# A change to a kernel

A Trainium2 kernel in raw Bass. Each change is traced through the code before it is run; then its result is given, and at the end why.

## The inputs

From the reference program:

~~~python
D_MODEL = 1024
BATCH = 1
SEQ = 1024
DEPTH = 2
GRID_W = 64
CTX_LEN = 256
EPS = 1e-6
NEG = -1e30
Q_BLOCK = 128
ROPE_DIM = 64
ROPE_THETA = 10000.0
A_HEADS = 8
A_KV_HEADS = 2
A_HEAD_DIM = ROPE_DIM
A_WINDOW = 128
B_HEADS = 4
B_HEAD_DIM = ROPE_DIM
C_HEADS = 4
C_Q_RANK = 256
C_KV_RANK = 128
C_NOPE_DIM = 128
C_ROPE_DIM = ROPE_DIM
C_V_DIM = 128
D_HEADS = 8
D_HEAD_DIM = 64
D_WIN_ROWS = 8
D_WIN_COLS = 16
MIX_EVEN = A_HEADS * A_HEAD_DIM + B_HEADS * 2 * B_HEAD_DIM
MIX_ODD = C_HEADS * C_V_DIM + D_HEADS * D_HEAD_DIM
EVEN_SPLITS = (A_HEADS * A_HEAD_DIM, A_KV_HEADS * A_HEAD_DIM, A_KV_HEADS * A_HEAD_DIM, B_HEADS * 2 * B_HEAD_DIM, B_HEADS * 2 * B_HEAD_DIM, B_HEADS * 2 * B_HEAD_DIM, MIX_EVEN)
ODD_SPLITS = (C_Q_RANK, C_KV_RANK, C_ROPE_DIM, D_HEADS * D_HEAD_DIM, D_HEADS * D_HEAD_DIM, D_HEADS * D_HEAD_DIM, MIX_ODD)
IN_EVEN = sum(EVEN_SPLITS)
IN_ODD = sum(ODD_SPLITS)
DEPTH_2 = 1
PLE_DIM = 256
HEAD_DIM = 64
ATTN_WIDTH = D_MODEL // 2
SSM_GROUP = 16
def setup_inputs(seed=0):
    out = dict(first_inputs(seed))
    for name, value in second_inputs(seed + 1).items():
        if name != "x":
            out[name + "_2"] = value
    return out
def setup_inputs(seed=0):
    import zlib
    import numpy as np
    out = dict(_drawn_inputs(seed))
    spreads = {}
    factors = {'ev_norm_g': 8.0,
     'ev_b_ada': 3.395,
     'ev_a_sink': 8.0,
     'ev_b_lambda': 8.0,
     'ev_b_subln_g': 8.0,
     'od_norm_g': 8.0,
     'od_b_ada': 4.978,
     'od_c_q_norm_g': 8.0,
     'od_c_kv_norm_g': 8.0,
     'od_d_rpb': 8.0,
     'final_norm_g': 3.056,
     'mix_norm_2': 8.0,
     'q_norm_2': 8.0,
     'k_norm_2': 8.0,
     'lambda_re_2': 64.0,
     'lambda_im_2': 55.016,
     'log_dt_2': 57.976,
     'b_re_2': 64.0,
     'b_im_2': 64.0,
     'c_re_2': 64.0,
     'c_im_2': 64.0,
     'b_glu_2': 40.836,
     'ple_norm_2': 64.0,
     'p_2': 2.893,
     'w_ple_gate_2': 4.329,
     'w_ple_proj_2': 2.895}
    for name, (base, spread) in spreads.items():
        noise = np.random.default_rng([zlib.crc32(name.encode()), seed]).standard_normal(out[name].shape)
        drawn = base * np.exp(spread * noise) if base else spread * noise
        out[name] = jnp.asarray(drawn.astype(out[name].dtype))
    for name, factor in factors.items():
        out[name] = (out[name] * factor).astype(out[name].dtype)
    return out
~~~

## The kernel

This version passes the check below. Parts that the changes do not touch are left out, as marked.

~~~python
import math
from contextlib import ExitStack
import numpy as np
import concourse.bass as bass
from concourse import mybir
F32 = mybir.dt.float32
ACT = mybir.ActivationFunctionType
ALU = mybir.AluOpType
AX_X = mybir.AxisListType.X
P = 128
D = 1024
KC = D // P
S = 1024
L = 256
NT = S // P
NTC = (S + L) // P
EPS = 1e-6
MASKED = -3e30
HD = 64
# ... lines 20 to 60 left out
    }
class Ring:
    def __init__(self, tensor, banks, full, drained):
        self.tensor, self.banks, self.full, self.drained = tensor, banks, full, drained
        self.side, self.count, self.total = [], [], {"act": 0, "dve": 0}
    def new(self, side):
        self.total[side] += 1
        self.side.append(side)
        self.count.append(self.total[side])
        return len(self.side) - 1
    def bank(self, f):
        return self.tensor[:, self.banks[f % len(self.banks)], :]
    def wait_free(self, eng, f):
        if f >= len(self.banks):
            self.wait_drained(eng, f - len(self.banks))
    def wait_full(self, eng, f):
        eng.wait_ge(self.full, f + 1)
    def wait_drained(self, eng, f):
        eng.wait_ge(self.drained[self.side[f]], self.count[f])
    def written(self, ins):
        ins.then_inc(self.full, 1)
    def consumed(self, ins, f):
        ins.then_inc(self.drained[self.side[f]], 1)
def build(nc, io, out):
    x, ctx_in = io["x"][0], io["ctx"][0]
    ctx = ExitStack()
    with ctx:
        def sb(name, n, dt=F32):
            return ctx.enter_context(nc.sbuf_tensor(name, [P, n], dt))
        def sem(name):
            return ctx.enter_context(nc.semaphore(name))
        dram = lambda name, shape: nc.dram_tensor(name, shape, F32, kind="Internal").ap()
# ... lines 93 to 95 left out
        y_window = dram("y_window", [P, 4, S + L])
        inverse_window = dram("inverse_window", [8, S + L])
# ... lines 98 to 113 left out
        RQ = sb("RQ", 16384)
        RW = sb("RW", 2 * 4096)
        RP = sb("RP", 7168)
        RX = sb("RX", 3 * 1024)
# ... lines 118 to 127 left out
        hT3 = hT[:, :].rearrange("p (k t) -> p k t", k=KC)
# ... lines 129 to 134 left out
        psum = ctx.enter_context(nc.psum_tensor("psum", [P, 8, 512], F32))
        HALVES = ("window", "grid", "dilated")
        ACROSS = ('window', 'grid', 'dilated')
        divided = [0]
        main = Ring(psum, [0, 1, 2, 3, 4], sem("main_full"), {"act": sem("main_read_act"), "dve": sem("main_read_dve")})
        turn = Ring(psum, [5, 6], sem("turn_full"), {"act": sem("turn_read_act"), "dve": sem("turn_read_dve")})
        early = Ring(psum, [7], sem("first_modulation_full"), {"dve": sem("first_modulation_read"), "act": sem("first_modulation_copied")})
        s_first = sem("conditions_loaded")
        s_scale = sem("first_scales_ready")
# ... lines 144 to 153 left out
        s_w = [sem(f"weights{i}_loaded") for i in range(6)]
# ... lines 155 to 173 left out
        s_tables = sem("bias_tables_ready")
# ... lines 175 to 180 stand in the diff
        s_scaled = sem("columns_scaled")
# ... lines 182 to 252 left out
        weights = []
        slot_weights = [[] for _ in range(6)]
        def new_weights(src, k, ncols, slot=None):
            if slot is None:
                slot = (len(slot_weights[0]) + len(slot_weights[1])) % 2
            before = slot_weights[slot][-1] if slot_weights[slot] else None
            weights.append({"src": src, "k": k, "c": ncols, "last": None, "slot": slot, "loads": 1,
                            "before": before, "nth": len(slot_weights[slot])})
            slot_weights[slot].append(len(weights) - 1)
            return len(weights) - 1
        def kview(ap):
            return ap.rearrange("(k p) c -> p k c", p=P)
        def w_buf(n):
            w = weights[n]
            o, home = (w["slot"] % 2 * 4096, RW) if w["slot"] < 2 else ((w["slot"] - 2) * 4096, RQ)
            return home[:, o:o + w["k"] * w["c"]].rearrange("p (k c) -> p k c", k=w["k"])
        def wait_weights(eng, n):
            eng.wait_ge(s_w[weights[n]["slot"]], 16 * weights[n]["loads"] * (weights[n]["nth"] + 1))
# ... lines 271 to 295 left out
        def plan_groups(tiles, gain, modulated, by_columns=False):
# ... lines 297 to 299 left out
                g = {"tiles": tiles[at:at + n], "first": xn_count[0] + at, "after": None, "gain": gain, "mod": modulated,
                     "j": 1 if tiles[at] >= NT else 0, "by_columns": by_columns, "fills": [None] * KC, "planned": 0, "side": None}
# ... lines 302 to 304 left out
        def planned(schedule):
            at = {}
            for place, g, n in schedule:
                at.setdefault(place, []).extend((g, k) for k in range(g["planned"], g["planned"] + n))
                g["planned"] += n
            return at
# ... lines 311 to 314 left out
                    xn_group.extend(g["fills"][-1] for _ in g["tiles"])
        def plan_norm(tiles, gain, modulated):
            gs = plan_groups(tiles, gain, modulated)
            jobs = planned([(0, gs[0], KC)])[0]
            number_turns(jobs)
            r = {"kind": "norm", "tiles": [{"t": t, "x": new_x(), "rq": new_rms(), "xn": xn_count[0] + i}
                                           for i, t in enumerate(tiles)], "groups": gs, "jobs": jobs}
            xn_count[0] += len(tiles)
            return r
        def new_stage(f):
            stage_fill.append(f)
            return len(stage_fill) - 1
        def plan_proj(src, k, ncols, kind, tiles, dst, side="dve", turns=0, lhs=None, gain=None, y=None, turned_by=None,
                      back=False, hooks=None, jobs={}, needs={}):
            n = new_weights(src, k, ncols)
            r = {"kind": kind, "w": n, "dst": dst, "turns": turns, "lhs": lhs or "h", "gain": gain, "y": y, "tiles": [],
                 "back": back}
            for at, t in enumerate(tiles):
                j = {"t": t, "m": main.new(side), "hook": None, "jobs": jobs.get(at, []), "needs": needs.get(at)}
                if hooks and t in hooks:
                    j["hook"] = hooks[t]
                    number_hook(hooks[t])
                number_turns(j["jobs"])
                if turns:
                    who = turned_by or "act"
                    if who == "both":
                        who = "act" if t % 2 else "dve"
                    j["f"] = turn.new(who)
                    j["st"] = new_stage(j["f"])
                if kind in ("latent_in", "qknorm"):
                    j["rq"] = new_rms()
                r["tiles"].append(j)
                weights[n]["last"] = j["m"]
            return r
        seven_slabs = [0]
        row_pairs = [0]
        def new_slab(n, pieces):
            seven_slabs[0] += 1
            return {"n": n, "w": w_buf(n), "pieces": pieces, "ready": 4 * seven_slabs[0]}
# ... lines 354 to 394 left out
        def plan_seven(kind, src, tiles, dst, plain, pieces, sums_at, first_at, y=None, gain=None, back=False, turned_by=None, ahead=(),
# ... lines 396 to 399 left out
            r = {"kind": kind, "w": n, "dst": dst, "turns": turns, "lhs": "h", "gain": gain, "y": y, "tiles": [], "back": back,
                 "plain": [], "seven": [], "slab": new_slab(n, pieces), "first_at": first_at, "ahead": ahead}
# ... lines 402 to 415 left out
                r["tiles"].append(j)
# ... lines 417 to 432 left out
                r["tiles"] += [a, b]
            if kind == "gate":
                y_free[first:] = [(s_stage, j["st"] + 1) for j in r["tiles"]]
# ... lines 436 to 446 stand in the diff
                block = [w_buf(n)[:, :, 256 * b + P * j:256 * b + P * j + P] for j in range(2)]
                at = 2048 * (row_pairs[0] % 2)
                view = sums_at[:, at:at + 2048].rearrange("p (i k t) -> p i k t", i=4, k=4)
                r["rows"].append(new_rows(None, *block, [view[:, j] for j in range(4)]))
                r["rows"][-1]["n"] = n
            def new_load(b, blocks, tok):
                gated_count[0] += 1
                y_free.append((s_gated, gated_count[0]))
                r["loads"].append({"g": len(y_free) - 1, "ready": gated_count[0], "y": y[:, b:b + blocks, tok], "blocks": blocks,
                                   "inverse": [inverse[2 * b + lane:2 * b + 2 * blocks:2, tok] for lane in range(2)]})
                return r["loads"][-1]
            r["context_loads"] = [new_load(b, 2, slice(S, S + L)) for b in (0, 2) if context]
            for g in range(2):
                for b in range(2):
                    q = new_quad(r["columns"][g], r["rows"][b])
                    q["halves"] = [(2 * b + j, g, new_load(2 * b + j, 1, slice(512 * g, 512 * g + 512))) for j in (1, 0)]
                    weights[n]["last"] = q["p3"]
                    r["quads"].append(q)
            r["gated"] = gated_count[0]
            return r
# ... lines 467 to 474 left out
        def plan_direct(src, k, blocks, ntok, dst, rhs="h"):
# ... lines 476 to 485 left out
        def plan_pairs(kind, pairs, scale, asides=()):
# ... lines 487 to 512 left out
                        u["turns"].append({"ring": turn, "c": chunk_count[0], "tiles": tiles[:8], "halves": halves, "f": halves[1],
                                           "end": chunk_count[0] + 2, "home": 0})
                        chunk_count[0] += 2
                    u["turns"].append({"ring": turn, "c": chunk_count[0], "tiles": tiles[-2:], "f": turn.new("act"),
                                       "end": chunk_count[0] + 2, "home": 1})
# ... lines 518 to 521 left out
                        u["turns"].append({"ring": ring, "tiles": tiles[at:at + w], "end": chunk_count[0] + 2,
                                           "home": RP[:, 5120 + P * at:5120 + P * (at + w)] if at < 16 else RS[:, 1536:2048]})
# ... lines 524 to 527 left out
                    ch = {"ring": turn, "c": chunk_count[0], "tiles": tiles[cuts[c]:cuts[c + 1]], "end": chunk_count[0] + 1}
# ... lines 529 to 549 left out
            def ask(nxt, at, every):
                if todo and at % every == 2:
                    a = todo[0]
                    nxt["aside"] = (a, plan_ada_chunk(a))
# ... lines 554 to 559 stand in the diff
                def number_piece(at, c):
# ... lines 561 to 565 left out
                        number_piece(at, c)
# ... lines 567 to 574 stand in the diff
                    for ch in (u["turns"][0], u["turns"][2], u["turns"][1]):
# ... lines 576 to 596 left out
        def plan_out_pairs(w_out, tiles, yT, src, dst, kind, gain, modulated, schedule, pieces, sums_at):
            ws = [new_weights(kview(w_out[:, 512 * j:512 * j + 512]), KC, 512) for j in range(2)]
            gs = plan_groups(tiles, gain, modulated, kind == "gated")
            for g in gs[1:] if kind == "gated" else ():
                g["side"] = "act"
            r = {"kind": kind, "w": ws, "yT": yT, "src": src, "dst": dst, "tiles": [], "groups": gs, "gated_here": False,
                 "jobs": planned([(place, gs[g], n) for place, g, n in schedule]), "pairs_out": [],
                 "slabs": [new_slab(n, p) for n, p in zip(ws, pieces)]}
            for i, t in enumerate(tiles):
                r["tiles"].append({"t": t, "m": [None, None], "x": new_x(), "xn": xn_count[0] + i, "rq": None, "rq2": None, "at": i,
                                   "turned": None})
            def turn_later(i):
                r["tiles"][i]["turned"] = turn.new("act")
# ... lines 610 to 616 left out
                pair = {"at": p, "tiles": r["tiles"][2 * p:2 * p + 2], "quads": [None, None]}
                r["pairs_out"].append(pair)
                for name in ("rq", "rq2") if kind == "final" else ("rq",):
                    for j in pair["tiles"]:
# ... lines 621 to 626 left out
                        for i, j in enumerate(pair["tiles"]):
# ... lines 628 to 640 left out
        stages = []
        with_ctx, tokens = list(range(NTC)), list(range(NT))
# ... lines 643 to 647 left out
        for q in range(4):
            n = new_weights(shift_and_scale[:, :, :, q, :], KC, 512, slot=2 + q)
            weights[n]["loads"] = 2
            even_cols["w"].append(n)
            even_cols["steps"].append({"n": n, "fill": early.new("dve" if q else "act"), "turned": early.new("dve")})
        stages += [even_cols, plan_norm(with_ctx, 0, True)]
        first_norm, gs = stages[-1], stages[-1]["groups"]
        gs[1]["side"] = "act"
        def plan_first(src, tiles, dst):
            n = new_weights(src, KC, 512)
            r = {"kind": "rope", "w": n, "dst": dst, "turns": 4, "lhs": "h", "gain": None, "back": False}
            jobs = planned([(t, gs[1], 2) for t in range(4)] + [(4, gs[2], 3), (5, gs[2], 3), (6, gs[2], 2)])
            now = {3: [0], 4: [1], 5: [2, 3], 6: [4, 5], 7: [6], 8: [7], 9: [8]}
            r["tiles"] = [{"t": t, "m": main.new("dve"), "hook": None, "jobs": jobs.get(t, []), "now": now.get(t, []),
                           "needs": {4: gs[1], 8: gs[2]}.get(t)} for t in tiles]
            for j in r["tiles"]:
                if j["t"] < 4:
                    number_turns(j["jobs"])
                for i in j["now"] + ([9] if j["t"] == 9 else []):
                    r["tiles"][i]["f"] = turn.new("act")
                    r["tiles"][i]["st"] = new_stage(r["tiles"][i]["f"])
                if j["t"] >= 4:
                    number_turns(j["jobs"])
            weights[n]["last"] = r["tiles"][-1]["m"]
            return r
        we = io["ev_w_in"][0]
# ... lines 674 to 688 left out
            return local + [{"at": at, "k0": S, "w": L, "add": None}], tiles
        pairs = []
# ... lines 691 to 700 left out
        pairs = []
# ... lines 702 to 708 left out
        stages += [plan_seven(kind, kview(we[:, 768 + 512 * j:1280 + 512 * j]), with_ctx, dst_j, (2, 0, 0)[j], homes[j % 2],
                              RP[:, 0:4096], RQ[:, 15360:15616], turned_by="act",
                              ahead=pairs[:2] if kind == "copy" else (), ahead_sums=RP[:, 5120:7168])
                   for j, (kind, dst_j) in enumerate((("rope", qbT), ("rope", kbT), ("copy", vb)))]
        att_diff = plan_pairs("diff", pairs, HD ** -0.5, [odd_cols])
        stages.append(att_diff)
        yT = q_view(0, 8, 1280)
# ... lines 716 to 722 stand in the diff
        def out_sums_at(y):
            def at(p):
                v = hT3[:, :, S:S + L] if p == 1 else y[:, :, 256 * (p - 2):256 * (p - 1)]
# ... lines 726 to 735 left out
        qnT, knT, vm, kpT = q_view(0, 4, 1024), q_view(4096, 4, 1280), q_view(9216, 10, 512), RQ[:, 14336:15616]
        qpT = RX[:, 0:2048].rearrange("p (a b) -> p a b", a=2)
        cqT = RP[:, 0:2048].rearrange("p (a b) -> p a b", a=2)
        ckvT = RP[:, 2048:3328].rearrange("p (a b) -> p a b", a=1)
        gs = out_even["groups"]
        turns_odd = planned([(i, gs[2], 2 if i == 0 else 1) for i in range(7)])
        stages.append(plan_proj(kview(wo[:, 0:448]), KC, 448, "latent_in", with_ctx, (cqT, ckvT, kpT), turns=4,
                                jobs=turns_odd, needs={0: gs[1], 8: gs[2]}))
        wqb = io["od_c_w_qb"][0]
        wkvb = io["od_c_w_kvb"][0]
        stages.append(plan_direct(kview(wqb), 2, [192 * h for h in range(4)], S, qnT, rhs="cq"))
        stages.append(plan_proj(kview(wqb), 2, 768, "rope_part", tokens, qpT, turns=2, lhs="cq"))
        stages.append(plan_direct(kview(wkvb), 1, [256 * h for h in range(4)], S + L, knT, rhs="ckv"))
        stages.append(plan_proj(kview(wkvb), 1, 1024, "copy", with_ctx, vm, side="act", lhs="ckv"))
        pairs = []
        for t in tokens:
            for hp in range(2):
                pairs.append({"t": t, "hp": hp, "first": hp == 0, "last": hp == 1, "pieces": full_pieces(0, S + L),
                              "key_tiles": list(range(NTC)),
# ... lines 755 to 761 left out
        columns = [[RQ[:, 9216 + 1024 * i:10240 + 1024 * i] for i in range(4)],
# ... lines 763 to 775 left out
        pairs = []
# ... lines 777 to 786 left out
        at = lambda home, *cs: [home[:, c:c + 1024] for c in cs]
        columns = [at(RX, 0, 1024) + at(RQ, 12288, 13312), at(RQ, 14336, 8192, 9216, 11264)]
# ... lines 789 to 796 left out
        gs = out_odd["groups"]
# ... lines 798 to 815 left out
        pairs = []
# ... lines 817 to 845 left out
        for _ in range(4):
            ssm["send"].append((main.new("dve"), main.new("dve")))
            plan_gate()
        for _ in range(4):
# ... lines 850 to 855 left out
        for _ in range(4):
# ... lines 857 to 870 left out
        gs = stages[-1]["groups"]
        out_mix = stages[-1]
        ple = {"kind": "ple", "w": [], "tiles": [], "pairs_ple": [], "slabs": [], "order": []}
# ... lines 874 to 878 left out
        ple["tiles"] = [{"t": t, "x": new_x(), "fg": [None, None], "fp": [None, None], "jobs": [[], []]} for t in tokens]
        for p in range(4):
            pair = {"at": p, "tiles": ple["tiles"][2 * p:2 * p + 2], "quads": [None, None]}
# ... lines 882 to 886 left out
                    for i, j in enumerate(pair["tiles"]):
# ... lines 888 to 895 left out
                        pair["tiles"][i]["fp"][c] = main.new("dve")
# ... lines 897 to 901 left out
        for i, st in enumerate(stages):
# ... lines 903 to 910 left out
            if i < out_even["tiles"][0]["x"]:
# ... lines 912 to 950 left out
                    for j in s["tiles"]:
# ... lines 952 to 965 left out
        last_norm = all_stages[1]["tiles"][-1]["xn"]
# ... lines 967 to 979 left out
            v = RP[:, at:at + P * len(ch["tiles"])].rearrange("p (i q) -> p i q", q=P)
# ... lines 981 to 998 left out
        def normed_out(g, k, src):
            t0, n = g["tiles"][0] * P, len(g["tiles"]) * P
            if not g["by_columns"] or t0 >= S:
# ... lines 1002 to 1007 stand in the diff
        end_turned = RP[:, 0:4096].rearrange("p (r j n) -> p r j n", r=16, j=2)
# ... lines 1009 to 1043 left out
        def _(sp):
            row = lambda ap, n: ap.rearrange("(a n) -> a n", a=1).broadcast_to([P, n])
            for n in range(n_weights):
                w = weights[n]
                if w["before"] is not None:
                    (early if w["before"] in even_cols["w"] else main).wait_full(sp, weights[w["before"]]["last"])
# ... lines 1050 to 1056 left out
                if n == even_cols["w"][1]:
                    sp.dma_start(w_buf(f)[:, 0:4, :], weights[f]["src"][:, 0:4, :]).then_inc(s_half, 16)
                if n == even_cols["w"][3]:
                    sp.dma_start(w_buf(f)[:, 4:KC, :], weights[f]["src"][:, 4:KC, :]).then_inc(s_w[weights[f]["slot"]], 16)
# ... lines 1061 to 1070 left out
                j = ple["tiles"][i]
# ... lines 1072 to 1075 left out
                sp.wait_ge(s_final[r], 32 * len(range(r, len(ple["tiles"]), 4)))
# ... lines 1077 to 1092 left out
                    turn.wait_full(gp, out_mix["tiles"][i - 3]["turned"])
# ... lines 1094 to 1119 left out
                    for j in st["tiles"]:
# ... lines 1121 to 1153 left out
                        gp.wait_ge(s_xn, out_odd["tiles"][-1]["xn"] + 1)
# ... lines 1155 to 1186 left out
                        gp.tensor_scalar(slots[:, 2 * (u["at"] % 3):2 * (u["at"] % 3) + 2, u["w"]],
                                         sink[:, 2 * u["hp"]:2 * u["hp"] + 2], 1.0, None, ALU.mult).then_inc(s_sink, 1)
# ... lines 1189 to 1252 left out
                    for j in st["tiles"]:
# ... lines 1254 to 1278 left out
                    ts = st["tiles"]
# ... lines 1280 to 1353 left out
                    load_y_and_gate(out_mix["tiles"][0])
                    gp.dma_start(p_nat, io["p_2"][0, 0].rearrange("(t p) c -> p t c", p=P)).then_inc(s_p, 16)
                    store_gate(st["gates"][12])
                    for j in out_mix["tiles"][1:3]:
# ... lines 1358 to 1362 left out
                    ts = st["tiles"]
                    for i, j in enumerate(ts):
                        if i < 4:
                            gp.wait_ge(s_xn, out_mix["tiles"][4 + i]["xn"] + 1)
# ... lines 1367 to 1370 left out
        def _(pe):
            def lhs_of(kind, t, k):
                if kind == "h":
                    return hT3[:, k, t * P:(t + 1) * P]
                if kind == "h8":
                    return hT3[:, k, t:S:8]
                return (cqT if kind == "cq" else ckvT)[:, k, t * P:(t + 1) * P]
            def wait_group(g):
                turn.wait_drained(pe, g["fills"][-1])
                turn.wait_drained(pe, g["fills"][-2])
            def turn_groups(jobs):
                for g, k in jobs:
                    if k == 0:
                        pe.wait_ge(s_xn, g["first"] + len(g["tiles"]))
                    f = g["fills"][k]
                    turn.wait_free(pe, f)
                    for i in range(len(g["tiles"])):
                        last = pe.transpose(turn.bank(f)[:, i * P:(i + 1) * P],
                                            xn_slot(g["first"] + i)[:, k * P:(k + 1) * P], ident[:, :])
                    turn.written(last)
# ... lines 1391 to 1399 left out
            def turn_stage(st, j):
                pe.wait_ge(s_stage, j["st"] + 1)
                turn.wait_free(pe, j["f"])
                for i in range(first_column(st["kind"], j["t"]) // P, st["turns"]):
                    last = pe.transpose(turn.bank(j["f"])[:, i * P:(i + 1) * P],
                                        stage_slot(j["st"])[:, i * P:(i + 1) * P], ident[:, :])
                turn.written(last)
# ... lines 1407 to 1433 left out
                    last = pe.transpose(turn.bank(f)[:, b * P:(b + 1) * P], y_tile(j["at"])[:, P * b:P * b + P], ident[:, :])
# ... lines 1435 to 1511 left out
            def idle_products(n):
                for _ in range(n):
                    pe.matmul(turn.bank(1), idle_zeros[:, 0:P], idle_zeros, start=True, stop=True)
# ... lines 1515 to 1534 left out
            def first_projection(st):
# ... lines 1536 to 1548 left out
                for j in st["tiles"][:4]:
                    main.wait_free(pe, j["m"])
                for kk in range(6):
                    if kk == 4:
                        wait_weights(pe, n)
                    turn.wait_drained(pe, g0["fills"][kk])
# ... lines 1555 to 1563 left out
                turn.wait_drained(pe, g0["fills"][6])
                turn.wait_drained(pe, g0["fills"][7])
                for j in st["tiles"]:
                    if j["t"] < 4:
                        product(j, 6)
                        main.written(product(j, 7))
                        turn_groups(j["jobs"])
                    else:
                        if j["needs"]:
                            wait_group(j["needs"])
                        main.wait_free(pe, j["m"])
                        for kk in range(KC):
                            last = product(j, kk)
                        main.written(last)
                    for i in j["now"]:
                        turn_stage(st, st["tiles"][i])
                    if j["t"] >= 4:
                        turn_groups(j["jobs"])
            pe.wait_ge(s_zeros, 1)
            idle_products(6)
            pe.wait_ge(s_first, 16 * 3)
            main.wait_free(pe, f_cond)
            main.written(pe.transpose(main.bank(f_cond)[:, 0:16], cond_rows, ident[0:16, 0:16]))
            idle_products(4)
            for si, st in enumerate(stages):
                k = st["kind"]
                if k in ("ada", "norm"):
                    continue
# ... lines 1592 to 1595 left out
                elif k in ("gated", "final", "plain"):
# ... lines 1597 to 1608 left out
                    for pair in st.get("pairs_out", []):
                        if pair["at"] == (0 if k == "final" else 1):
                            settle()
                        for c in range(2):
# ... lines 1613 to 1634 left out
                            for i, j in enumerate(pair["tiles"]):
# ... lines 1636 to 1641 left out
                                else:
                                    yT = [st["yT"][:, kk, j["t"] * P:(j["t"] + 1) * P] for kk in range(KC)]
# ... lines 1644 to 1656 left out
                elif k == "crossed":
# ... lines 1658 to 1668 left out
                    later += [(main, st["context"][2]), (main, st["quads"][-1]["p3"])]
# ... lines 1670 to 1676 stand in the diff
                                             start=kk == 0, stop=kk == KC - 1)
                        main.written(last)
# ... lines 1679 to 1703 left out
                elif k in PROJ:
# ... lines 1705 to 1707 left out
                    for j in st["plain"] if "seven" in st else st["tiles"]:
                        f = j["m"]
                        if j["needs"]:
                            wait_group(j["needs"])
                        main.wait_free(pe, f)
                        kn = weights[n]["k"]
                        for kk in range(kn):
# ... lines 1715 to 1721 left out
                            nc_ = int(np.prod(w.shape[1:]))
                            last = pe.matmul(main.bank(f)[:, c0:c0 + nc_], lhs_of(st["lhs"], j["t"], kk), w,
                                             start=kk == 0, stop=kk == kn - 1)
                        main.written(last)
                        if j["hook"]:
                            ssm_hook(j["hook"])
                        if unturned is not None:
                            turn_stage(*unturned)
# ... lines 1730 to 1764 left out
                    if st["turns"]:
                        fs = [(turn, j["f"]) for j in st["tiles"][-2:]] + [(main, st["tiles"][-1]["m"])]
                    else:
                        fs = [(main, st["tiles"][-1]["m"])]
                    if k == "copy":
                        copied += fs
                    else:
                        later += fs
                elif k in PAIRS:
                    pending += later
# ... lines 1775 to 1824 left out
                    def turn_back(u):
                        pe.wait_ge(s_ot, u["g"] + 1)
                        main.wait_free(pe, u["back"])
                        main.written(pe.transpose(main.bank(u["back"])[:, 0:P], pair_out(u["g"]), ident[:, :]))
                    if k == "diff":
                        for i, u in enumerate(ps):
# ... lines 1831 to 1835 left out
                                pair_values(ps[i - 1], slice(None))
# ... lines 1837 to 1842 stand in the diff
                    if k in HALVES:
# ... lines 1844 to 2145 left out
        def _(dve):
            made, latest = {}, [None]
            def sig(ins, s, first=0):
                made[s.name] = made.get(s.name, first) + 1
                ins.then_inc(s, 1)
                latest[0] = (s, made[s.name])
# ... lines 2152 to 2157 left out
            def mark(s):
                fence()
                sig(dve.memset(dummy[:, 0:1], 0.0), s)
            def drained(ring, ins, f):
                sig(ins, ring.drained["dve"])
            tt, ts, stt = dve.tensor_tensor, dve.tensor_scalar, dve.scalar_tensor_tensor
            dve.memset(epsc, EPS)
            dve.memset(zero, 0.0)
            fence()
            sig(dve.memset(idle_zeros, 0.0), s_zeros)
# ... lines 2168 to 2539 left out
            for si, st in enumerate(stages):
# ... lines 2541 to 2570 left out
                elif k == "crossed":
# ... lines 2572 to 2577 left out
                    for b in (1, 3):
                        f = st["context"][b]
                        main.wait_full(dve, f)
                        drained(main, dve.tensor_copy(st["dst"][1][:, b, S:S + L], main.bank(f)[:, 0:L]), f)
# ... lines 2582 to 2590 left out
                elif k == "across":
# ... lines 2592 to 2604 left out
                    for i, q in enumerate(st["quads"]):
# ... lines 2606 to 2628 left out
                        last_quarter(q, so_a)
# ... lines 2630 to 2637 stand in the diff
                        for args, so in (((b, g, for_b), so_b), ((a, g, for_a), so_a)):
# ... lines 2639 to 2643 left out
                elif k == "direct":
                    for e in st["fills"]:
                        if main.side[e["m"]] == "dve":
                            main.wait_full(dve, e["m"])
                            drained(main, dve.tensor_copy(st["dst"][:, e["b"], e["t0"]:e["t0"] + e["n"]],
# ... lines 2649 to 2773 left out
                elif k in PAIRS:
# ... lines 2775 to 2834 left out
                    def divide(u):
# ... lines 2836 to 2841 left out
                        if u["at"] >= 3:
                            if k in HALVES:
                                main.wait_drained(dve, ps[u["at"] - 3]["back"])
# ... lines 2845 to 2847 left out
                    def pair_y(u):
# ... lines 2849 to 2857 left out
                        main.wait_full(dve, u["back"])
                        o = pair_block(st, u["block"])[:, u["y"]:u["y"] + P].rearrange("p (l c) -> p l c", l=2)
                        r = recips[:, u["at"] % 3, :].unsqueeze(2).broadcast_to([P, 2, HD])
                        drained(main, tt(o, main.bank(u["back"])[:, 0:P].rearrange("p (l c) -> p l c", l=2), r, ALU.mult), u["back"])
# ... lines 2862 to 2865 left out
                    if k == "diff":
                        for i, u in enumerate(ps):
                            for ahead in ps[i + 2:i + 3]:
                                diff_minima(ahead)
                            for ahead in ps[i + 1:i + 2]:
# ... lines 2871 to 2876 stand in the diff
                            minima(ps[0], lane, c)
# ... lines 2878 to 2908 left out
                elif k == "ssm_prep":
                    vector_ssm_prep(dve, st, step, sig, drained, mark)
                elif k == "ssm":
                    vector_ssm(dve, st, step, sig, drained, fence, mark)
# ... lines 2913 to 2952 left out
        def _(act):
# ... lines 2954 to 3079 left out
            for si, st in enumerate(stages):
# ... lines 3081 to 3149 left out
                elif k == "crossed":
# ... lines 3151 to 3154 left out
                    for q in st["quads"]:
                        main.wait_full(act, q["p1"])
# ... lines 3157 to 3162 stand in the diff
                        main.wait_full(act, q["p1"])
                        main.consumed(fn(st["first_at"], main.bank(q["p1"])[:, 0:256], ACT.Copy), q["p1"])
# ... lines 3165 to 3168 left out
                        for j, g, _ in q["halves"]:
# ... lines 3170 to 3172 left out
                            fn(so, so, ACT.Silu).then_inc(s_tile_silu, 1)
# ... lines 3174 to 3179 left out
                elif k in PROJ:
# ... lines 3181 to 3187 left out
                    for j in st["plain"] if "seven" in st else st["tiles"]:
# ... lines 3189 to 3208 left out
                        if j["hook"] == "end":
                            for q, ft in enumerate(prep["wt"]):
                                turn.wait_full(act, ft)
                                turn.consumed(fn(end_turned[:, 2 * q:2 * q + 2, :, :].rearrange("p r j n -> p (r j n)"),
                                                 turn.bank(ft), ACT.Copy), ft)
                        if unturned is not None and turn.side[unturned[1]["f"]] == "act":
                            turned(*unturned)
                        unturned = (st, j) if st["turns"] else None
                        normed_groups(j["jobs"])
                    if "seven" in st:
                        to_turn = [unturned] if unturned is not None else carried
# ... lines 3220 to 3235 left out
                elif k in PAIRS:
                    ps = st["pairs"]
                    def exponential(u, lane):
# ... lines 3239 to 3250 left out
                        fn(pr, pr, ACT.Exp, bias=mins[:, at, lane, n - 1:n], scale=-1.0, accum_out=total).then_inc(s_pexp, 1)
# ... lines 3252 to 3410 left out
def kernel(**inputs):
# ... lines 3412 to 3415 left out
    for name, a in list(inputs.items()) + list(shape_constants().items()):
        a = np.ascontiguousarray(a)
        arrays[f"in_{name}"] = a
        io[name] = nc.dram_tensor(f"in_{name}", a.shape, mybir.dt.from_np(a.dtype), kind="ExternalInput").ap()
# ... lines 3420 to 3423 left out
~~~

## The check

Each version is built for the chip and then run in the instruction-level simulator with its race detector on. The run must end, and the outputs must be finite and agree with the reference within bounds. A version can fail by a data race, a semaphore race, a deadlock, NaN or inf, wrong values, a read of memory that it has not written, or a refusal by the build. The simulator fills memory that was never written with NaN and refuses most reads of bytes that still belong to an earlier tile. The race detector takes semaphore waits and drains, with what follows from them, as order. Queue order serves between TensorE's matmuls and transposes, except in the row-tile case below; on another engine it does not order a compute instruction's write after an earlier compute instruction's read, whatever the distance. It also counts as data races, when nothing orders them, two engines on one PSUM bank and 32-partition quadrant, reads included; two matmuls from different row tiles of one tiling mode into one bank and quadrant; and two Pool instructions in which different Q7 cores both read or both write the same 16 partitions, the cores being counted from each operand's start partition. A wait on an engine's compute instruction covers its earlier compute instructions. Most reads of SBUF or PSUM bytes last written under another tensor's name are refused, padding included.

## Change 1, to the kernel above

~~~diff
--- before.py
+++ after.py
@@ -175,6 +175,8 @@
         s_sink = sem("sink_columns_ready")
         s_pexp = sem("pair_probabilities_ready")
         s_chunk = sem("pair_values_chunk_summed")
+        s_context_gate = sem("context_gate_silu_ready")
+        s_context_sum = sem("context_gate_summed")
         s_ot = sem("pair_outputs_copied")
         s_rec = sem("pair_reciprocals_ready")
         s_gated = sem("columns_gated")
@@ -436,11 +438,12 @@
             return r
         y_free = []
         gated_count, scaled_count = [0], [0]
-        def plan_across(src, dst, columns, sums_at, first_at, y, inverse, context, back):
+        def plan_across(src, dst, columns, sums_at, first_at, y, inverse, context, back, ahead=()):
             n = new_weights(src, KC, 512)
             r = {"kind": "across", "w": n, "dst": dst, "context": [], "quads": [], "columns": [], "rows": [], "first_at": first_at,
                  "loads": [], "back": back}
-            r["context"] = [main.new("act") for _ in range(4 if context else 0)]
+            r["ahead"] = len(ahead)
+            r["context"] = list(ahead) + [main.new("act") for _ in range(4 - len(ahead) if context else 0)]
             for g in range(2):
                 r["columns"].append(new_columns(hT3[:, :, 512 * g:512 * g + 512], columns[g]))
             for b in range(2):
@@ -554,6 +557,11 @@
                     if len(a["steps"]) == a["chunks"] + 1:
                         todo.pop(0)
             if kind == "diff":
+                steps = [(b, kk) for b in range(3) for kk in range(KC)]
+                spare, context, done = {}, [], 0
+                for i, n in enumerate((3, 3, 2, 3, 3, 2, 4, 4)):
+                    spare[len(pairs) - 8 + i] = steps[done:done + n]
+                    done += n
                 for u in pairs[2:]:
                     for pc in u["pieces"]:
                         pc["rings"], pc["m"] = [main, main], [None, None]
@@ -567,8 +575,10 @@
                 for at in range(len(pairs)):
                     number_unit(at + 2)
                     ask(pairs[at], at, 6)
+                    if at in spare and spare[at][0][1] == 0:
+                        context.append(main.new("dve"))
                 assert not todo
-                return {"kind": kind, "pairs": pairs, "scale": scale, "asides": list(asides)}
+                return {"kind": kind, "pairs": pairs, "scale": scale, "asides": list(asides), "spare": spare, "context": context}
             number_scores(pairs[0])
             for at, u in enumerate(pairs):
                 if kind == "latent":
@@ -716,7 +726,9 @@
         at = lambda home, *cs: [home[:, c:c + 1024] for c in cs]
         columns = [at(RQ, 10240, 11264, 12288, 13312), at(RQ, 14336, 15360) + at(RX, 0, 1024)]
         gate_homes = RP[:, 2048:6144], RP[:, 6144:6400]
-        stages.append(plan_across(kview(we[:, 2304:2816]), yT[:, 0:4, :], columns, *gate_homes, y_window, inverse_window, True, False))
+        stages.append(plan_across(kview(we[:, 2304:2816]), yT[:, 0:4, :], columns, *gate_homes, y_window, inverse_window, True, False,
+                                  att_diff["context"]))
+        att_diff["next"] = stages[-1]
         stages.append(plan_seven("gate", kview(we[:, 2816:3328]), with_ctx, yT[:, 4:8, :], 0, at(RQ, 10240, 11264, 12288),
                                  *gate_homes, (y_even, 512), gain="subln"))
         first_group = [((4, 1), 0, 2), ((5, 0), 0, 2), ((5, 1), 0, 2), ((6, 0), 0, 2)]
@@ -1002,6 +1014,8 @@
                 return hT3[:, k, t0:t0 + n], src
             o = hT3[:, k, 0:S].rearrange("p (b r c) -> p r b c", b=8, r=16)[:, t0 // 64:(t0 + n) // 64]
             return o, src.rearrange("p (r b c) -> p r b c", b=8, c=8)
+        def context_ahead(b):
+            return RX[:, 256 + L * b:256 + L * b + L]
         def wait_turns_free(eng, f):
             turn.wait_full(eng, f)
         endw = [RQ[:, 4096 + 2048 * i:6144 + 2048 * i].rearrange("p (r s c) -> p r s c", r=16, s=8) for i in range(2)]
@@ -1670,7 +1684,7 @@
                 elif k == "across":
                     settle()
                     wait_weights(pe, st["w"])
-                    for b, f in enumerate(st["context"]):
+                    for b, f in list(enumerate(st["context"]))[st["ahead"]:]:
                         main.wait_free(pe, f)
                         for kk in range(KC):
                             last = pe.matmul(main.bank(f)[:, 0:L], w_buf(st["w"])[:, kk, b * P:(b + 1) * P], hT3[:, kk, S:S + L],
@@ -1837,6 +1851,17 @@
                             turn_chunk(u, u["turns"][-1])
                             if u["aside"]:
                                 modulation(*u["aside"])
+                            for b, kk in st["spare"].get(u["at"], ()):
+                                f, n = st["context"][b], st["next"]["w"]
+                                if kk == 0:
+                                    wait_weights(pe, n)
+                                    main.wait_free(pe, f)
+                                last = pe.matmul(main.bank(f)[:, 0:L], w_buf(n)[:, kk, b * P:(b + 1) * P], hT3[:, kk, S:S + L],
+                                                 start=kk == 0, stop=kk == KC - 1)
+                                if kk == 0:
+                                    main.written(last)
+                                elif kk == KC - 1:
+                                    last.then_inc(s_context_sum, 1)
                         pair_values(ps[-1], slice(None))
                         continue
                     scores(ps[0], ps[0]["pieces"])
@@ -2630,8 +2655,11 @@
                         mark(s_tile_sum)
                         if i == 0:
                             for n, e in enumerate(st["context_loads"]):
-                                for f in st["context"][2 * n:2 * n + 2]:
-                                    main.wait_drained(dve, f)
+                                for b in (2 * n, 2 * n + 1):
+                                    if b < st["ahead"]:
+                                        dve.wait_ge(s_context_gate, b + 1)
+                                    else:
+                                        main.wait_drained(dve, st["context"][b])
                                 dve.wait_ge(s_scaled, e["ready"])
                                 o = st["dst"][:, 2 * n:2 * n + 2, S:S + L]
                                 sig(tt(o, o, y_stage(e["g"]).rearrange("p (b c) -> p b c", b=2), ALU.mult), s_gated)
@@ -2871,6 +2899,11 @@
                                 divide(ahead)
                             if u["aside"]:
                                 modulation(*u["aside"])
+                            for b, kk in st["spare"].get(u["at"], ()):
+                                if kk == KC - 1:
+                                    f = st["context"][b]
+                                    dve.wait_ge(s_context_sum, b + 1)
+                                    drained(main, dve.tensor_copy(context_ahead(b), main.bank(f)[:, 0:L]), f)
                         continue
                     for c in range(len(ps[0]["pieces"])):
                         for lane in range(2):
@@ -3157,6 +3190,10 @@
                         main.consumed(fn(st["first_at"], main.bank(q["p1"])[:, 0:256], ACT.Copy), q["p1"])
                 elif k == "across":
                     for b, f in enumerate(st["context"]):
+                        if b < st["ahead"]:
+                            main.wait_drained(act, f)
+                            fn(st["dst"][:, b, S:S + L], context_ahead(b), ACT.Silu).then_inc(s_context_gate, 1)
+                            continue
                         main.wait_full(act, f)
                         main.consumed(fn(st["dst"][:, b, S:S + L], main.bank(f)[:, 0:L], ACT.Silu), f)
                     for q in st["quads"]:
~~~

### Trace

1. The hunks, in order.
- Two semaphores are added: `s_context_gate` and `s_context_sum`.
- `plan_across` takes `ahead` fills as its first context entries.
- `plan_pairs("diff")` builds `spare`, 24 (b, kk) steps over the last 8 units, and allocates one `main.new("dve")` per block b.
- The plan hands `att_diff["context"]` to the window gate and sets `att_diff["next"]`.
- `context_ahead(b)` is RX columns 256+256b to 512+256b, so 256..1023 for b = 0..2.
- PE across skips the three ahead blocks. PE diff issues the spare matmuls, counting `main_full` at kk 0 and `s_context_sum` at kk 7.
- DVE across waits on `s_context_gate` for those blocks. DVE diff copies the bank to RX and adds to `main_read_dve`.
- ACT across runs Silu from RX into `dst` and adds to `s_context_gate`.

2. The schedule. Let A = len(pairs)-8. The counts (3,3,2,3,3,2,4,4) sum to 24 = 3·8. Block 0 takes kk 0-2 at A, 3-5 at A+1 and 6-7 at A+2. Block 1 runs over A+3..A+5 and block 2 over A+6, A+7. The tests `spare[at][0][1] == 0` are true at A, A+3 and A+6, so there are three fills and the b index matches.

3. Are the matmuls legal? The output is [128, 256] fp32, 1 KiB inside one 2 KiB bank. Each block starts with `start=True` and accumulates across other matmuls. Trainium's PSUM notes say a first matmul clears the written bits of its own bank and quadrants only, so matmuls in other banks between kk 2 and kk 3 leave the partial sum alone. The bank must therefore stay unused by others until kk 7 and the copy.

4. How many main fills come between? Diff units have `pc["rings"] = [main, main]`, one fill per lane and piece. The turns plan places `tiles[:8]` in a deeper branch and `tiles[-2:]` always, which fits context query units with 2 key tiles: one 256-wide piece, two fills. The branch condition is left out. On that reading the last 8 units (4 heads × 2 context tiles) are the short ones. With block 0 as fill f, allocated after `number_unit(A+2)`, `number_unit(A+3)` gives f+1, f+2 and `number_unit(A+4)` gives f+3, f+4. All five banks are then in use, and no wrap occurs before kk 7 at A+2. `number_unit(A+5)` gives f+5, which takes the bank of f again. So the partial sum itself survives, if value fills are not on `main` (those lines are left out).

5. Does the early `main_full` increment mislead a reader? Fill f is counted at kk 0, which keeps later fills at the right count. Its only reader waits `s_context_sum >= b + 1`, attached to the kk 7 matmul; matmuls complete in program order. The values 1, 2, 3 match blocks 0, 1, 2. This side holds.

6. Does the drain side hold likewise? `wait_free(pe, f+5)` calls `wait_drained(pe, f)`, which is `wait_ge(main_read_dve, count[f])`. This is a count, so it identifies f only if DVE drains its fills in numbering order. Let count[f] = c. Who drains the scores? ACT takes `fn(pr, pr, ACT.Exp, bias=mins..., scale=-1.0)`, in place on a buffer that already holds negated scores, with minima beside it. The DVE routine `diff_minima` is what makes minima from the full banks. Its body and the side in `number_piece` are left out; this division of work points to the "dve" side.

7. DVE's program from its printed loop is then:
- unit A: minima of A+2, the earlier fills, leaving the count at c-1. The spare block has no kk 7, so no copy.
- unit A+1: `for ahead in ps[i + 2:i + 3]: diff_minima(ahead)` drains f+1 and f+2. The count goes to c, then c+1. No copy.
- unit A+2: minima of A+4 drain f+3 and f+4, count c+3. Then `divide`, then the spare copy of f, count c+4.
The value c is thus reached by the drain of f+1, one whole unit before the copy of f.

8. What does PE do at A+3? Just before it, kk 7 of block 0 is issued at the end of A+2. Next come the scores for A+5. Fill f+5 waits for `main_read_dve >= c`, which is already met, and writes bank(f) with `start=True`. DVE may still be waiting on `s_context_sum`, or be inside `tensor_copy(context_ahead(0), main.bank(f)[:, 0:L])`. Fill f+6 asks for c+1, also met. Could another wait stand between? `pair_values` and `turn_chunk` follow exponentials of units whose minima DVE has already made; these do not need the copy at the end of DVE's A+2. No printed line orders the copy before f+5. PE writes and DVE reads one bank and all quadrants unordered, and a late copy would also read scores instead of gate sums.

9. Block 1 repeats it. Its fill g = f+7 is numbered at A+3, while the scores of A+6 and A+7 (g+1..g+4) drain before its copy at A+5. No further scores exist, so g+5 is a later fill: block 2 is itself g+5, at A+6. It waits for count[g], already met by g+1, and rewrites the bank of g at kk 0 while the copy at A+5 may be pending. The same hole shows there.

10. Block 2 has no scores after it. ACT's `main.wait_drained(act, f)` for block 2 is met only after that copy, since it is last in DVE's diff program. For blocks 0 and 1 it could by its count alone be met early; ACT's earlier waits are left out.

11. RX. The next plan gives `at(RX, 0, 1024)` to the second column group, covering RX 0..2047, including 256..1023. ACT reads there at the start of across. What holds the column writer back is left out, so this stays a second possible race. `dst` is written by ACT as before, and DVE's multiply waits `s_context_gate >= b+1`, values 1..3. Block 3 keeps the old ring wait.

12. Weights. PE waits `wait_weights(pe, n)` at kk 0 of each block, and the sync load waits only for the earlier user of the slot, which ended before unit A. No cycle is visible, since `wait_free` of f+5 is met early instead of never.

13. Ranking: the early release of the bank through a count met by out-of-order drains comes first, on blocks 0 and 1. It rests on the score fills being on the "dve" side, which is inferred. The RX overlap comes second. Forecast: a data race on a main PSUM bank between the next fill and DVE's copy.

Verdict before the run: it fails with a data race (chance of passing: 24 in 100).

### Result

The version failed with a data race.

~~~text
PsumBankConflict: PSUM bank conflict (core 0): DVE READ(psum) and the earlier PE WRITE(psum) both use PSUM bank 2, partitions 0-31, and nothing orders them: the earlier instruction is PE instruction #3187 and engine DVE is only synchronized with PE instructions through #3186.
Prior Instruction I-5568 :  PE Matmult wait:S[main_read_dve]>=488 out=[dt.float32@psum_set+1024:[[4096, 128], [1, 256]]] in=[dt.float32@RQ_set+1056000:[[16384, 64], [1, 256]], dt.float32@RQ_set+1051008:[[16384, 64], [1, 128]]] start_tensor_calc=True stop_tensor_calc=True tile_size=(64, 128) tile_position=(64, 0)  update:S[main_full]++1
Current Instruction I-16556 : DVE TensorCopy wait:S[context_gate_summed]>=1 out=[dt.float32@RX_set+256:[[3072, 128], [1, 256]]] in=[dt.float32@psum_set+1024:[[4096, 128], [1, 256]]]  update:S[main_read_dve]++1
~~~

## Trying a fix

Step 8 found it. I-5568, the score matmul after block 0's last product, waits `main_read_dve` >= 488, met without the copy, and writes bank 2; DVE's I-16556 reads it there. The context fills need their own drain count, which also cures blocks 1 and 2.

~~~diff
--- before.py
+++ after.py
@@ -63,5 +63,5 @@
     def __init__(self, tensor, banks, full, drained):
         self.tensor, self.banks, self.full, self.drained = tensor, banks, full, drained
-        self.side, self.count, self.total = [], [], {"act": 0, "dve": 0}
+        self.side, self.count, self.total = [], [], {side: 0 for side in drained}
     def new(self, side):
         self.total[side] += 1
@@ -137,5 +137,6 @@
         ACROSS = ('window', 'grid', 'dilated')
         divided = [0]
-        main = Ring(psum, [0, 1, 2, 3, 4], sem("main_full"), {"act": sem("main_read_act"), "dve": sem("main_read_dve")})
+        main = Ring(psum, [0, 1, 2, 3, 4], sem("main_full"), {"act": sem("main_read_act"), "dve": sem("main_read_dve"),
+                                                              "context": sem("main_read_context")})
         turn = Ring(psum, [5, 6], sem("turn_full"), {"act": sem("turn_read_act"), "dve": sem("turn_read_dve")})
         early = Ring(psum, [7], sem("first_modulation_full"), {"dve": sem("first_modulation_read"), "act": sem("first_modulation_copied")})
@@ -577,5 +578,5 @@
                     ask(pairs[at], at, 6)
                     if at in spare and spare[at][0][1] == 0:
-                        context.append(main.new("dve"))
+                        context.append(main.new("context"))
                 assert not todo
                 return {"kind": kind, "pairs": pairs, "scale": scale, "asides": list(asides), "spare": spare, "context": context}
@@ -2904,5 +2905,5 @@
                                     f = st["context"][b]
                                     dve.wait_ge(s_context_sum, b + 1)
-                                    drained(main, dve.tensor_copy(context_ahead(b), main.bank(f)[:, 0:L]), f)
+                                    sig(dve.tensor_copy(context_ahead(b), main.bank(f)[:, 0:L]), main.drained["context"])
                         continue
                     for c in range(len(ps[0]["pieces"])):
~~~

`wait_free` for the next user of each context bank now waits for that block's own copy, 1, 2 or 3 on the new semaphore, and ACT's `wait_drained` becomes exact. The other DVE fills keep a count in their drain order. New risks are one more semaphore and a cycle, should `divide` need PE work behind the held scores. The RX overlap of step 11 may still show; on balance a pass is likelier. Chance of passing: 66 in 100.

The patched version passed the check.

The pass confirms the cause. The patch cures it: each context bank is released by its own copy. The feared cycle and an RX race did not show, though nothing was run on a chip. "cures blocks 1 and 2" is too wide: block 2's copy was already DVE's last diff drain, as step 10 says. The patch gives up only the early release, keeps all of the change and adds one semaphore; no hunk was tested alone.

## Why change 1 failed

`Ring` proves a drain by count alone, so each side must be drained in numbering order. That rule comes from the code. Before the change, ACT read all four context fills through `main.consumed`, in numbering order.

A chip has no order here either. The Trainium skill's PSUM page says an overlap of two engines on one bank and quadrant raises an error and mostly corrupts reads; a late copy would read scores.

The trace in hindsight. The forecast was right, and the cause is the real one. Steps 6 to 8 decided it, and they hold. Recounted, the 24 steps, the five banks, c+4 and g = f+7 hold too. Steps 4, 6 and 8 leaned on left-out lines for two fills per unit, the "dve" side and PE's score order; the message confirms a score matmul waiting on `main_read_dve` beside block 0's copy. Step 9's repeat on block 1 was not run to a report, and the repair removes it too. Step 11's doubt on RX was never reported: the patched version keeps the same RX columns and the check found no race. Step 12's remark that the slot's earlier user ended before unit A rests on unprinted lines.

To carry over. When a change adds a fill to a ring whose release is a per-side count, check that the draining engine consumes it before every later-numbered fill of that side; otherwise a later drain meets its count and frees its bank early.
